# A change to a kernel

A Trainium2 kernel in raw Bass. Each change is traced through the code before it is run; then its result is given, and at the end why.

## The inputs

From the reference program:

~~~python
D_MODEL = 1024
BATCH = 1
SEQ = 512
DEPTH = 2
GRID_W = 64
CTX_LEN = 256
N_MIXERS = 2
NORM_EPS = 1e-6
MLA_HEADS = 8
QK_NOPE = 128
QK_ROPE = 64
V_DIM = 128
Q_LORA = 256
KV_LORA = 128
MLA_WIDTH = MLA_HEADS * V_DIM
MLA_IN_WIDTH = Q_LORA + KV_LORA + QK_ROPE + MLA_WIDTH
ROPE_AXIS_DIM = QK_ROPE // 2
ROPE_THETA = 10000.0
Q_BLOCK = 128
FOURIER_WIDTH = D_MODEL
FOURIER_GROUPS = 8
FOURIER_GROUP_DIM = FOURIER_WIDTH // FOURIER_GROUPS
N_MLA_LAYERS = (DEPTH + 1) // 2
N_FOURIER_LAYERS = DEPTH // 2
ADA_STD = 0.5 * D_MODEL ** -0.5
DEPTH_2 = 1
MOBA_HEADS = 8
MOBA_HEAD_DIM = 64
MOBA_BLOCK = 256
MOBA_TOPK = 3
MOBA_Q_CHUNK = 32
GLA_HEADS = 4
GLA_DK = D_MODEL // 2 // GLA_HEADS
GLA_DV = D_MODEL // GLA_HEADS
GLA_GATE_RANK = 16
GLA_GATE_TAU = 16.0
GLA_CHUNK = 64
T5_BUCKETS = 32
T5_MAX_DIST = 128
D_FF = 4 * D_MODEL
EPS = 1e-6
MOBA_WIDTH = MOBA_HEADS * MOBA_HEAD_DIM
GLA_K_WIDTH = GLA_HEADS * GLA_DK
GLA_V_WIDTH = GLA_HEADS * GLA_DV
D_IN = sum(IN_SPLIT_SIZES)
def setup_inputs(seed=0):
    out = dict(first_inputs(seed))
    for name, value in second_inputs(seed + 1).items():
        if name != "x":
            out[name + "_2"] = value
    return out
def setup_inputs(seed=0):
    import zlib
    import numpy as np
    out = dict(_drawn_inputs(seed))
    spreads = {}
    factors = {'ctx': 7.263,
     'norm_g': 8.0,
     'b_ada': 3.451,
     'mla_g_qa': 8.0,
     'mla_g_kva': 8.0,
     'moba_q_norm_g_2': 8.0,
     'moba_k_norm_g_2': 8.0,
     'gla_gate_bias_2': 4.037,
     'gla_out_norm_g_2': 3.493,
     't5_bias_2': 3.232}
    for name, (base, spread) in spreads.items():
        noise = np.random.default_rng([zlib.crc32(name.encode()), seed]).standard_normal(out[name].shape)
        drawn = base * np.exp(spread * noise) if base else spread * noise
        out[name] = jnp.asarray(drawn.astype(out[name].dtype))
    for name, factor in factors.items():
        out[name] = (out[name] * factor).astype(out[name].dtype)
    return out
~~~

## The kernel

This version passes the check below. Parts that the changes do not touch are left out, as marked.

~~~python
import math
from contextlib import ExitStack
import numpy as np
import concourse.bass as bass
from concourse import mybir
P = 128
T = 512
TC = 256
TK = T + TC
D = 1024
KC = D // P
TT = T // P
EPS = 1e-6
NEG = -1e30
# ... lines 15 to 20 left out
GRID_W = 64
GROUP = 128
HALF = T // 2
MH = 8
MD = 64
BUCKETS = 32
MAX_DIST = 128
TOEP = T + P
# ... lines 29 to 35 left out
A0, G1, HD, MO, FG, FZ, FO, MV, MK, MS, BM, GK, GG, BG, WO, FF = (
# ... lines 37 to 43 left out
def shape_constants():
# ... lines 45 to 53 left out
    row = np.repeat(np.arange(T // GRID_W), GRID_W).astype(np.float32)
    col = np.tile(np.arange(GRID_W), T // GRID_W).astype(np.float32)
    cos, sin = [], []
    for pos in (row, col):
# ... lines 58 to 72 left out
    d = T - 1 - np.arange(TOEP)
    exact = BUCKETS // 2
    large = exact + (np.log(np.maximum(d, 1).astype(np.float32) / np.float32(exact))
                     / np.float32(math.log(MAX_DIST / exact)) * np.float32(BUCKETS - exact)).astype(np.int32)
    bucket = np.where(d < exact, np.maximum(d, 0), np.minimum(large, BUCKETS - 1))
    out["bucket_hot"] = ((np.arange(BUCKETS)[:, None] == bucket[None, :]) & (d >= 0)).astype(np.float32)
    out["mask_row"] = np.tile(np.where(d >= 0, 0.0, NEG).astype(np.float32), (P, 1))
# ... lines 80 to 82 left out
        self.sem, self.base, self.k = sem, 0, 0
# ... lines 84 to 92 left out
def build(nc, d):
# ... lines 94 to 98 left out
    with ctx:
        KB = 1024
        BASE = 16512
        def at(name, kb, shape, dt=f32):
            return nc.alloc_sbuf_tensor_at(name, shape, dt, offset=BASE + int(kb * KB))
        def sem(name):
            return ctx.enter_context(nc.semaphore(name))
# ... lines 106 to 115 left out
        IDENT = at("ident", 152, [P, P])
        WT, KS = at("token_sums", 152.5, [P, 8, 2]), at("mk_head_sums", 152.5625, [P, TT, MH])
        WM, RT, EW = at("token_mix", 152.6875, [P, TT]), at("token_rstd", 152.71875, [P, TT]), at("token_eps", 152.75, [P, TT])
        QR = at("mq_rstd", 152.8125, [P, 4, TT, 2])
        ONES = at("ones", 153, [P, P])
# ... lines 121 to 125 left out
        CACT = at("c_act", 154.5625, [P, KC, 2])
# ... lines 127 to 134 left out
        RS = at("rstd", 156, [P, T])
        ACC = at("sq_sum", 158, [P, T])
        SQ = at("squares", 160, [P, 2, T])
        E = at("stage", 164, [P, 2, T])
# ... lines 139 to 162 stand in the diff
        RQ = at("cq_rstd", 146, [P, T])
        RKV = at("ckv_rstd", 140, [P, TK])
        CQH, CQL = at("cq_hi", 168, [P, 2, T], f32r), at("cq_lo", 172, [P, 2, T], f32r)
        CKH, CKL = at("ckv_hi", 176, [P, TK], f32r), at("ckv_lo", 179, [P, TK], f32r)
# ... lines 167 to 185 left out
        def m_slot(q):
            return slice(P * (q * (q + 1) // 2), P * ((q + 1) * (q + 2) // 2))
        BIAS = at("toeplitz_bias", 120, [P, MH, T])
# ... lines 189 to 227 left out
        PB = ctx.enter_context(nc.psum_tensor("psum", [P, 8 * T], f32))
        def bank(b, n=T, o=0):
            return PB[:, b * T + o:b * T + o + n]
# ... lines 231 to 242 left out
        def f(ap):
            return ap.bitcast(f32)
        raw_full = [sem(f"raw_full{s}") for s in range(2)]
        hi_done = sem("w_hi_done")
        lo_done = sem("w_lo_done")
        tile_done = sem("tile_done")
# ... lines 249 to 254 left out
        s_t5 = sem("t5_loaded")
        s_adaw = [sem("ada_loaded0"), sem("ada_loaded1")]
        ones_set = sem("ones_set")
        cols_t = sem("cols_transposed")
        cols_done = sem("cols_done")
        cact_done = sem("c_act_done")
# ... lines 261 to 271 stand in the diff
        bias_row = sem("bias_row_done")
        bias_out = sem("bias_stored")
        link_s = sem("vector_steps")
# ... lines 275 to 286 left out
        HALVES = (slice(0, HALF), slice(HALF, T))
# ... lines 288 to 324 left out
        toep = nc.dram_tensor("bias_scratch", (MH, P, TOEP), f32)
# ... lines 326 to 330 left out
        def tile_no(t0, i, j, per=4):
            return t0 + j if i is None else per * i + (t0 + j)
        def u_stage(c):
# ... lines 334 to 342 stand in the diff
            return AACC[(0, 1, 2, 0, 0, 2, 0, 1)[r]][:]
        def ada_source(r):
            return AD[0] if r == 0 else AL4 if r == 4 else AB[(r + 1) % 2]
# ... lines 346 to 352 left out
        def unit_out(j, u):
            if u == TURNED:
                return PB[:, 2 * T:2 * T + TK]
# ... lines 356 to 364 left out
        K_GAIN = slice(ROW["k_norm"], ROW["k_norm"] + 1)
# ... lines 366 to 374 left out
        def _(sp):
            def ada_weights(q):
                return d["w_ada"][q // 6, :, (q % 6) * T:(q % 6 + 1) * T].rearrange("(k p) n -> p k n", p=P)
            sp.dma_start(IDENT[:], d["identity"]).then_inc(s_const, 16)
            for n in range(2):
# ... lines 380 to 391 stand in the diff
                sp.dma_start(RAW[:, j % 2, :].rearrange("p (k n) -> p k n", k=k), src.rearrange("(k p) n -> p k n", p=P))\
                    .then_inc(raw_full[j % 2], 16)
            def key_rope_tile():
                sp.wait_ge(lo_done, 2)
                cols = RAW[:, 1, :].rearrange("p (k n) -> p k n", k=KC)
                src = d["mla_w_in"][:, 3 * P:3 * P + ROPE].rearrange("(k p) n -> p k n", p=P)
                sp.dma_start(cols[:, :, 0:ROPE], src).then_inc(kv_raw[1], 16)
                sp.dma_start(cols[:, :, ROPE:P], src).then_inc(raw_full[1], 16)
            def load(t0, n, w, c0):
                if n == 1:
                    for j in range(4):
                        load_tile(t0, None, j, w[:, c0 + j * P:c0 + (j + 1) * P], KC)
                else:
                    with sp.Fori(0, n) as i:
                        for j in range(4):
                            load_tile(t0, i, j, w[:, bass.ds(4 * P * i + (c0 + j * P), P)], KC)
# ... lines 408 to 431 stand in the diff
            gate_tile(3)
            sp.wait_ge(tile_done, 4)
            gate_load(2)
# ... lines 435 to 439 left out
            def head_weights(h):
                sp.wait_ge(lo_done, HD + h - 1)
# ... lines 442 to 451 left out
            def out_tile(j):
                load_tile(MO + j - j % 4, None, j % 4, d["mla_w_out"][:, j * P:(j + 1) * P], KC)
# ... lines 454 to 473 left out
            mw, kw, vw = MH * MD, GH * DK, GH * DV
            sp.wait_ge(f_lo, KC)
            sp.wait_ge(bias_out, 16)
            sp.dma_start(BIAS[:], bass.AP(toep, P - 1, [[TOEP - 1, P], [P * TOEP, MH], [1, T]])).then_inc(s_bias, 16)
            for t0, c0 in ((MV, 2 * mw), (MK, mw)):
                for j in range(4):
                    load_tile(t0, None, j, w[2 * P * j:2 * P * (j + 1), c0:c0 + T], 2)
            gates = 3 * mw + 2 * kw + vw + RANK + vw
            for n in range(12):
                c0 = P * n if n < 4 else gates + P * (n - 4)
                load_tile(MS + n - n % 4, None, n % 4, w[:, c0:c0 + P], KC)
            for j in range(4):
                load_tile(BM, None, j, d["w_branch_moba_2"][:, 2 * P * j:2 * P * (j + 1)], 4)
            sp.wait_ge(o_lo, HEADS + MH)
# ... lines 488 to 492 left out
            with sp.Fori(0, 2) as i:
                for j in range(4):
                    load_tile(GK, i, j, w[:, bass.ds(2 * P * i + (3 * mw + kw * (j // 2) + P * (j % 2)), P)], KC, 12)
                for j in range(4):
                    load_tile(GK + 4, i, j, w[:, bass.ds(2 * DV * i + (3 * mw + 2 * kw + P * j), P)], KC, 12)
                for j in range(4):
                    load_tile(GK + 8, i, j, w[:, bass.ds(2 * DV * i + (low + RANK + P * j), P)], KC, 12)
# ... lines 500 to 502 left out
            def quarter(i):
                for b in range(8):
                    c = slice(D * 3 + P * b, D * 3 + P * (b + 1)) if i is None else bass.ds(D * i + P * b, P)
                    load_tile(FF + 48 * (i is None) + (b // 4) * 4, i, b % 4, d["w_up_2"][:, c], KC, 16)
                for b in range(8):
                    r = slice(D * 3, D * 4) if i is None else bass.ds(D * i, D)
                    load_tile(FF + 48 * (i is None) + 8 + (b // 4) * 4, i, b % 4, d["w_down_2"][r, P * b:P * (b + 1)], KC, 16)
# ... lines 510 to 513 left out
            for m in range(2 * TT):
                sp.wait_ge(out_c, m + 1)
                half = slice((m // TT) * T, (m // TT + 1) * T)
                sp.dma_start(d["out"][(m % TT) * P:(m % TT + 1) * P, half], OUT[:, m % TT, half]).then_inc(out_s, 16)
            sp.wait_ge(out_s, 16 * 2 * TT)
        @block.gpsimd
        def _(pool):
            def split_lo(t0, i, j, per=4):
                pool.wait_ge(hi_done, tile_no(t0 + 1, i, j, per))
                pool.tensor_tensor(WL[:, j, :], RAW[:, j % 2, :], f(WH[:, j, :]), ALU.subtract).then_inc(lo_done, 1)
# ... lines 524 to 527 left out
            def add_square(n, c, slot):
                pool.wait_ge(norm["sq"], so_far(n, "sq") + c + 1)
                pool.wait_ge(norm["acc"], so_far(n, "acc") + c + 2)
                pool.tensor_tensor(ACC[:], ACC[:], SQ[:, slot, :], ALU.add).then_inc(norm["acc"], 1)
# ... lines 532 to 538 left out
            def head_lo(h):
                pool.wait_ge(hi_done, HD + h + 1)
                pool.tensor_tensor(WL[:, h % 4, 0:768], RAW[:, h % 2, 0:768], f(WH[:, h % 4, 0:768]), ALU.subtract).then_inc(lo_done, 1)
# ... lines 542 to 546 left out
            def add_half_square(n, cols):
                pool.wait_ge(norm["sq"], n + 1)
                pool.wait_ge(norm["acc"], n + 2)
                pool.tensor_tensor(ACC[:, cols], ACC[:, cols], SQ[:, n % 2, cols], ALU.add).then_inc(norm["acc"], 1)
# ... lines 551 to 567 left out
            pool.wait_ge(ada_mm, ADA0 + 8)
            clear_sum(1)
            pool.memset(ACC2[:], 0.0).then_inc(s2_acc, 1)
            with pool.Fori(0, 2) as i:
                for j in range(4):
# ... lines 573 to 575 left out
                    pool.tensor_tensor(ACC2[:], ACC2[:], E[:, j % 2, :], ALU.add).then_inc(s2_acc, 1)
# ... lines 577 to 613 left out
        def _(act):
            def split_hi(t0, i, j, per=4):
                act.wait_ge(raw_full[j % 2], raw_count(t0, i, j, per))
                act.activation(WH[:, j, :], RAW[:, j % 2, :], ACT.Copy).then_inc(hi_done, 1)
# ... lines 618 to 626 left out
            def x_copy(c):
                act.wait_ge(x_t, c + 1)
                act.activation(HT[:, c, :], bank(c % 6), ACT.Copy).then_inc(x_copied, 1)
            for c in range(4):
                x_copy(c)
# ... lines 632 to 639 stand in the diff
            act.wait_ge(s_x[1], 16)
            for m in range(TT):
                if m >= 1:
                    act.wait_ge(row_ss, m)
                act.activation(JUNK[:], XTOK[:, m, :], ACT.Square, accum_out=RSC[:, m:m + 1]).then_inc(row_ss, 1)
# ... lines 645 to 668 stand in the diff
                act.activation(JUNK[:], CTOK[:, m, :], ACT.Square, accum_out=RSC[:, TT + m:TT + m + 1]).then_inc(row_ss, 1)
            act.wait_ge(row_ss, 7)
# ... lines 671 to 677 stand in the diff
            act.wait_ge(kv_raw[1], 16)
            split_hi(A0, None, 3)
            for c in range(KC):
                act.wait_ge(u0_e, KC + c + 1)
                act.activation(UCH[:, c, :], E[:, c % 2, 0:TC], ACT.Copy).then_inc(u0_hi, 1)
            for j in range(4):
# ... lines 684 to 687 left out
                elif j == 2:
# ... lines 689 to 695 left out
                split_hi(G1, None, j)
# ... lines 697 to 706 left out
            for r in range(7):
                act.wait_ge(tile_done, G1 + r + 1)
                act.activation(SG[:, r, :], bank(r % 4), ACT.Silu)
                if r < 4:
                    split_hi(G1 + 4, None, r)
# ... lines 712 to 717 left out
                elif r == 3:
                    act.wait_ge(a_n, 2)
                    act.activation(CQH[:], CQ[:], ACT.Copy).then_inc(a_hi, 1)
                elif r == 4:
                    act.wait_ge(a_n, 3)
                    act.activation(CKH[:], CK[:], ACT.Copy).then_inc(a_hi, 1)
            def unit(j, u):
                par, out = j % 2, unit_out(j, u)
                if u == ROPED:
                    act.wait_ge(un_e, j // 2 + 1)
                    rows = slice(ROPE * par, ROPE * (par + 1))
# ... lines 729 to 733 left out
                elif u == NOPED:
                    act.activation(QNH[:, par, :], out, ACT.Copy).then_inc(un_hi, 1)
                elif u == K_LAT:
                    act.activation(KNH[par][:, TC:TK], out, ACT.Copy).then_inc(un_hi, 1)
                elif u == K_CTX:
# ... lines 739 to 741 left out
            def exps(j, q):
                n = 4 * j + q
                act.wait_ge(s_max, n + 1)
                act.activation(PA[:, q % 2, :], PB[:, (4 + 2 * (q % 2)) * T:(4 + 2 * (q % 2)) * T + TK], ACT.Exp,
                               bias=NMAX[:, q % 2:q % 2 + 1], accum_out=PSUM_[:, q % 2:q % 2 + 1]).then_inc(s_exp, 1)
            def turned(j, q):
                n = 4 * j + q
                act.wait_ge(t_mm, n + 1)
                act.activation(PTH[:, :, q * P:(q + 1) * P], PB[:, 2 * T:2 * T + TK].rearrange("p (k n) -> p k n", n=P),
# ... lines 751 to 841 left out
            with act.Fori(0, 2) as i:
# ... lines 843 to 850 left out
                def a_in(j):
                    act.wait_ge(d_mm, 4 * i + (j + 1))
                    act.activation(AH[:, j % 2, :], PB[:, 4 * T:6 * T], ACT.Copy).then_inc(d_hi, 1)
# ... lines 854 to 997 left out
            with act.Fori(0, 2) as i:
# ... lines 999 to 1050 left out
                def out_gate(j):
                    act.wait_ge(tile_done, tile_no(GK + 9, i, j, 12))
                    act.activation(SG[:, 4 * i + j, :], bank(gate_out_bank(j)), ACT.Silu).then_inc(y_s, 1)
                    split_hi(GK + 12, i, j, 12)
# ... lines 1055 to 1081 left out
            with act.Fori(0, 2) as i:
                for j in range(4):
                    act.wait_ge(tile_done, tile_no(GG + 1, i, j))
                    act.activation(GSIG[:, 4 * i + j, :], bank(4 + j), ACT.Sigmoid).then_inc(gg_s, 1)
                    split_hi(GG + 4, i, j)
            with act.Fori(0, 2) as i:
                for j in range(4):
                    c = 4 * i + j
                    act.wait_ge(tile_done, tile_no(BG + 1, i, j))
                    split_hi(BG + 4, i, j)
                    act.wait_ge(x_e, c + 1)
                    act.activation(UH[:, c, :], E[:, j % 2, :], ACT.Copy).then_inc(x_hi, 1)
            with act.Fori(0, 2) as i:
                for j in range(4):
# ... lines 1096 to 1101 left out
                    split_hi(WO + 4, i, j)
            root(2, 4)
            def quarter(i):
                t0 = FF + 48 * (i is None)
                at8 = lambda k: 24 + k if i is None else 8 * i + k
                for b in range(8):
# ... lines 1108 to 1112 left out
                    split_hi(t0 + (b // 4) * 4 + 4, i, j, 16)
# ... lines 1114 to 1116 left out
                for b in range(8 if i is not None else 4):
                    j = b % 4
                    act.wait_ge(tile_done, tile_no(t0 + 8 + (b // 4) * 4 + 1, i, j, 16))
                    split_hi(t0 + (b // 4) * 4 + 12, i, j, 16)
# ... lines 1121 to 1127 left out
        def _(v):
            steps = Steps(link_s)
            def link(ins):
                ins.then_inc(link_s, 1)
                steps.k += 1
                v.wait_ge(link_s, steps.now())
            v.memset(ONES[:], 1.0).then_inc(ones_set, 1)
            v.memset(EPST[:], EPS).then_inc(ones_set, 1)
            v.memset(RSC[:], 0.0).then_inc(ones_set, 1)
# ... lines 1137 to 1159 stand in the diff
                two = lambda ap: ap.rearrange("p (g c) -> p g c", c=KC)[:, :, chunks]
                part = bank(7, 32).rearrange("p (g c n) -> p g c n", g=2, n=2)[:, :, chunks, :]
                bias = two(COLS[:, b0:b0 + 16])
                v.tensor_tensor(two(ADAL[0][:, 0:16]), part[:, :, :, 0], bias, ALU.add)
                link(v.tensor_tensor(two(ADAC[:]), part[:, :, :, 1], bias, ALU.add))
                scales, weights = slice(KC + 4 * half, KC + 4 * half + 4), COLS[:, g0 + 4 * half:g0 + 4 * half + 4]
                v.scalar_tensor_tensor(MULL[0][:, chunks], ADAL[0][:, scales], 1.0, weights, ALU.add, ALU.mult)
                v.scalar_tensor_tensor(MULC[:, chunks], ADAC[:, scales], 1.0, weights, ALU.add, ALU.mult).then_inc(mod_done, 1)
                v.wait_ge(mod_done, half + 1)
# ... lines 1169 to 1182 stand in the diff
                first_modulation(half)
                lat_e(4 * half)
                lat_e(4 * half + 1)
                for c in range(4 * half, 4 * half + 4):
                    if c < 4 * half + 2:
# ... lines 1188 to 1191 left out
            def ctx_e(c):
                v.wait_ge(xn_t, c + 1)
                if c >= 2:
                    v.wait_ge(u0_lo, KC + c - 1)
                v.tensor_scalar(E[:, c % 2, 0:TC], turned_ctx(c), MULC[:, c:c + 1], ADAC[:, c:c + 1], ALU.mult, ALU.add).then_inc(u0_e, 1)
            def ctx_lo(c):
                v.wait_ge(u0_hi, KC + c + 1)
                v.tensor_tensor(UCL[:, c, :], E[:, c % 2, 0:TC], f(UCH[:, c, :]), ALU.subtract).then_inc(u0_lo, 1)
# ... lines 1200 to 1206 left out
            def rotate(out, src, tmp):
                v.tensor_tensor(out, src, COS[:], ALU.mult)
                link(v.stream_shuffle(tmp, src, swap))
                link(v.tensor_tensor(tmp, tmp, SIN[:], ALU.mult))
                return v.tensor_tensor(out, out, tmp, ALU.add)
            link(v.tensor_scalar(QGAIN[:], COLS[:, ROW["q_norm"]:ROW["q_norm"] + 1], MD ** -0.5, None, ALU.mult))
            link(v.tensor_scalar(COLS[:, ROW["g_qa"]:ROW["g_qa"] + 2], COLS[:, ROW["g_qa"]:ROW["g_qa"] + 2], MLA_SCALE, None, ALU.mult))
            def modulation(r, k0=0, k1=KC):
                if k0 == 0:
                    v.wait_ge(s_adaw[r % 2], 16 * (1 + r // 2 + 1))
                    if r == 3:
                        v.wait_ge(ada_mm, ADA0 + 1)
# ... lines 1219 to 1222 left out
                for k in range(k0, k1):
                    into = acc if k == KC - 1 else part
                    if k:
                        ins = v.scalar_tensor_tensor(into, w[:, k, :], CACT[:, k, 0:1], part, ALU.mult, ALU.add)
                    else:
                        ins = v.tensor_scalar(into, w[:, k, :], CACT[:, k, 0:1], None, ALU.mult)
                    if k < KC - 1:
                        link(ins)
# ... lines 1231 to 1240 left out
            link(v.reciprocal(RQ[:], RQ[:]))
# ... lines 1242 to 1245 left out
            link(v.reciprocal(RKV[:], RKV[:]))
# ... lines 1247 to 1251 left out
            def unit(j, u):
# ... lines 1253 to 1256 left out
                elif u == NOPED:
                    v.tensor_tensor(QNL[:, par, :], out, f(QNH[:, par, :]), ALU.subtract).then_inc(un_lo, 1)
                elif u == ROPED:
                    hi, lo = slice(ROPE * par, ROPE * (par + 1)), slice(ROPE * (1 - par), ROPE * (2 - par))
                    v.tensor_tensor(QPS[lo, par, :], QPF[hi, :], f(QPS[hi, par, :]), ALU.subtract).then_inc(un_lo, 1)
                elif u == K_LAT:
                    v.tensor_tensor(KNL[par][:, TC:TK], out, f(KNH[par][:, TC:TK]), ALU.subtract).then_inc(un_lo, 1)
                elif u == K_CTX:
# ... lines 1265 to 1277 left out
            def top(j, q):
                n, par = 4 * j + q, q % 2
                v.wait_ge(s_mm, n + 1)
                v.reduce_max(NMAX[:, par:par + 1], PB[:, (4 + 2 * par) * T:(4 + 2 * par) * T + TK], AX, negate=True).then_inc(s_max, 1)
# ... lines 1282 to 1296 left out
            v.wait_ge(ada_mm, ADA0 + 4)
# ... lines 1298 to 1349 left out
            def attention_added(c, out, cols):
                v.scalar_tensor_tensor(HT[:, c, cols], out, ADAL[0][:, 16 + c:17 + c], HT[:, c, cols], ALU.mult, ALU.add).then_inc(norm["h"], 1)
# ... lines 1352 to 1360 left out
            def half_lo(h, c):
                n = KC * h + c
                v.wait_ge(norm["hi"], n + 1)
                v.scalar_tensor_tensor(UL[:, c, HALVES[h]], norm_stage(h, c), ADAL[1][:, c:c + 1], f(UH[:, c, HALVES[h]]),
                                       ALU.add, ALU.subtract).then_inc(norm["lo"], 1)
# ... lines 1366 to 1373 left out
            for c in range(4, KC):
                v.wait_ge(mo_half, c - 3)
                attention_added(c, bank(c - 4, HALF), HALVES[0])
                if c == 6:
                    v.wait_ge(ada_mm, ADA0 + 6)
# ... lines 1379 to 1404 left out
            v.wait_ge(ada_mm, ADA0 + 8)
            link(v.tensor_tensor(ADAL[1][:, 16:24], mod[:, 24:32, 0], COLS[:, b0 + 40:b0 + 48], ALU.add))
            with v.Fori(0, 2) as i:
# ... lines 1408 to 1415 left out
                def a_in(j):
                    v.wait_ge(d_hi, 4 * i + (j + 1))
                    v.tensor_tensor(AL[:, j % 2, :], PB[:, 4 * T:6 * T], f(AH[:, j % 2, :]), ALU.subtract).then_inc(d_lo, 1)
# ... lines 1419 to 1454 left out
            v.tensor_scalar(EW[:], WM[:], EPS / D, EPS ** 3, ALU.mult, ALU.add).then_inc(s2_mix, 1)
# ... lines 1456 to 1460 left out
            v.scalar_tensor_tensor(RS[:], RS[:], EPS, bank(2), ALU.mult, ALU.add).then_inc(s2_mix, 1)
            rstd(1)
            for c in range(KC + 1):
                if c < KC:
                    if c >= 2:
                        v.wait_ge(u0_lo, 2 * KC + c - 1)
                    v.scalar_tensor_tensor(E[:, c % 2, :], HT[:, c, :], MULC[:, c:c + 1], RS[:], ALU.mult, ALU.mult).then_inc(u0_e, 1)
                if c >= 1:
                    m = c - 1
                    v.wait_ge(u0_hi, 2 * KC + c)
                    v.tensor_tensor(UL[:, m, :], E[:, m % 2, :], f(UH[:, m, :]), ALU.subtract).then_inc(u0_lo, 1)
# ... lines 1472 to 1483 left out
            def key_normed(m):
# ... lines 1485 to 1487 left out
                v.tensor_tensor(KT[:, m, :].rearrange(heads, d=MD), bank(m).rearrange(heads, d=MD),
                                KS[:, m, :].unsqueeze(2).to_broadcast([P, MH, MD]), ALU.mult).then_inc(k_n, 1)
# ... lines 1490 to 1578 left out
            for h in range(GH):
                v.wait_ge(l_up, h + 1)
                v.tensor_scalar(MN[:, h, :], bank(h), COLS[:, gb + h:gb + h + 1], 0.0, ALU.add, ALU.min).then_inc(l_min, 1)
# ... lines 1582 to 1584 left out
            for h in range(GH):
                v.tensor_tensor_scan(BT[:, h, :], RST[:], MN[:, h, :], 0.0, ALU.mult, ALU.add).then_inc(b_done, 1)
            v.wait_ge(s_mask, 128)
            with v.Fori(0, 2) as i:
                steps.loop(i, 2 * 7)
                def operands(hh):
# ... lines 1591 to 1595 left out
                    v.tensor_tensor(QS[:, :, 2, :], QS[:, :, 1, :], ends[:, :, 0:1].to_broadcast([P, TT, CH]), ALU.mult).then_inc(g_e, 1)
# ... lines 1597 to 1608 left out
                    v.tensor_tensor(KST[hh][:, :, 1, :], KST[hh][:, :, 0, :], ends[:, :, 1:2].to_broadcast([P, TT, CH]), ALU.mult).then_inc(kd_e, 1)
# ... lines 1610 to 1630 left out
                def states(hh):
# ... lines 1632 to 1635 left out
                    for c in range(1, TT - 1):
                        link(ins)
                        ins = v.scalar_tensor_tensor(SALL[:, c, :], SALL[:, c - 1, :], BDEC[:, hh, c:c + 1], kv_bank(hh, c), ALU.mult, ALU.add)
# ... lines 1639 to 1673 left out
            with v.Fori(0, 2) as i:
                steps.loop(i, 4)
                for j in range(4):
# ... lines 1677 to 1679 left out
                    link(v.tensor_tensor(E[:, j % 2, :], bank(j), GSIG[:, c, :], ALU.mult))
                    v.tensor_tensor(E[:, j % 2, :], E[:, j % 2, :], MX[:, c, :], ALU.add).then_inc(x_e, 1)
# ... lines 1682 to 1684 left out
            with v.Fori(0, 2) as i:
                for j in range(4):
                    c = 4 * i + j
                    v.wait_ge(tile_done, tile_no(WO + 1, i, j))
                    v.tensor_tensor(HT[:, c, :], bank(j), HT[:, c, :], ALU.add).then_inc(norm["h"], 1)
# ... lines 1690 to 1693 left out
            link(v.tensor_tensor(RS[:], RS[:], RS[:], ALU.mult))
            def quarter(i):
                t0 = FF + 48 * (i is None)
                at8 = lambda k: 24 + k if i is None else 8 * i + k
                for b in range(8):
                    v.wait_ge(f_r, at8(b + 1))
                    link(v.tensor_tensor(SQ[:, b % 2, :], E[:, b % 2, :], E[:, b % 2, :], ALU.mult))
                    v.wait_ge(f_sq, at8(b + 1))
                    v.tensor_tensor(UL[:, b, :], SQ[:, b % 2, :], f(UH[:, b, :]), ALU.subtract).then_inc(f_ylo, 1)
                for b in range(8):
                    v.wait_ge(tile_done, tile_no(t0 + 8 + (b // 4) * 4 + 1, i, b % 4, 16))
                    link(v.tensor_tensor(FTMP[:, b % 2, :], bank(b % 4), RS[:], ALU.mult))
                    v.tensor_tensor(HT[:, b, :], FTMP[:, b % 2, :], HT[:, b, :], ALU.add).then_inc(f_h, 1)
# ... lines 1707 to 1714 left out
        def _(pe):
# ... lines 1716 to 1721 left out
            def product(t, j, xh, xl, n=KC, ready=None, before=0, out=None):
                pe.wait_ge(lo_done, t + 1)
# ... lines 1724 to 1733 left out
            for _ in range(18):
                pe.matmul(bank(6, P), ONES[:], ONES[:], start=True, stop=True)
            pe.wait_ge(s_const, 16)
            def turn_x(c, m0, m1):
                if c >= 6:
                    pe.wait_ge(x_copied, c - 5)
                for m in range(m0, m1):
                    mm = pe.transpose(bank(c % 6, P, m * P), XTOK[:, m, c * P:(c + 1) * P], IDENT[:])
# ... lines 1742 to 1750 left out
            pe.transpose(bank(7, NROWS), VROWS[:], IDENT[0:NROWS, 0:NROWS]).then_inc(cols_t, 1)
# ... lines 1752 to 1755 left out
            def ada(q, k0=0, k1=KC):
                if k0 == 0:
                    pe.wait_ge(s_adaq[q], 16)
# ... lines 1759 to 1802 stand in the diff
                if c >= 2:
                    pe.wait_ge(u0_e, KC + c - 1)
                for m in range(TC // P):
                    mm = pe.transpose(turned_ctx(c)[:, m * P:(m + 1) * P], CTOK[:, m, c * P:(c + 1) * P], IDENT[:])
# ... lines 1807 to 1829 stand in the diff
                    mm = three(bank(2 + j, TC), wsl(WH, j, k), wsl(WL, j, k), UCH[:, k, :], UCL[:, k, :], k == 0, k == KC - 1)
                mm.then_inc(tile_done, 1)
                if j == 2:
                    for n in range(2):
                        pe.wait_ge(a_sq, n + 1)
                        pe.matmul(bank(6), ONES[:], SQ[:, n, :], start=n == 0, stop=n == 1).then_inc(a_ss, 1)
            pe.wait_ge(a_sq, 3)
            pe.matmul(bank(4, TC, TC), ONES[:], SQ[:, 1, 0:TC], start=True, stop=True).then_inc(a_ss, 1)
            def lat_key_sums():
                pe.wait_ge(a_sq, 4)
                pe.wait_ge(a_sqrt, 1)
                pe.matmul(bank(6), ONES[:], SQ[:, 0, :], start=True, stop=True).then_inc(a_ss, 1)
            def modulation(r):
                pe.wait_ge(ada_used, r + 1)
                for b in range(4):
                    mm = pe.matmul(bank(5, 2, 2 * (4 * r + b)), ada_sum(r)[:, b * P:(b + 1) * P], ONES[:, 0:2], start=True, stop=True)
                mm.then_inc(ada_mm, 1)
# ... lines 1847 to 1856 left out
            def unit(j, u):
                if u == TURNED:
                    pe.wait_ge(lo_done, HD + 4)
                    for k in range(TK // P):
                        mm = pe.transpose(unit_out(j, u)[:, k * P:(k + 1) * P], CK[:, k * P:(k + 1) * P], IDENT[:])
                    mm.then_inc(un_mm, 1)
                    return
                pe.wait_ge(lo_done, HD + j + 1)
                if u == NOPED and j and j % 2 == 0:
                    pe.wait_ge(un_raw, j // 2)
                elif u == K_CTX and j:
                    pe.wait_ge(un_lo, unit_no(j, NOPED))
                elif u == K_LAT and j >= 2:
# ... lines 1870 to 1876 left out
                elif u == K_LAT:
# ... lines 1878 to 1881 left out
            def scores(j, q):
# ... lines 1883 to 1887 left out
                s = slice(q * P, (q + 1) * P)
                for b, (k0, k1) in enumerate(((0, T), (T, TK))):
                    out = bank(4 + 2 * par + b, k1 - k0)
                    three(out, QNH[:, j % 2, s], QNL[:, j % 2, s], KNH[j % 2][:, k0:k1], KNL[j % 2][:, k0:k1], True, False)
                    pe.matmul(out, QPS[:, j % 2, s], KPH[:, k0:k1], start=False, stop=False)
                    mm = pe.matmul(out, QPS[:, j % 2, s], KPL[:, k0:k1], start=False, stop=True)
                mm.then_inc(s_mm, 1)
            def turn(j, q):
# ... lines 1896 to 1898 left out
                for k in range(TK // P):
                    mm = pe.transpose(bank(2, P, k * P), PA[:, q % 2, k * P:(k + 1) * P], IDENT[:])
                mm.then_inc(t_mm, 1)
            def weigh(j, q0=0, q1=4):
# ... lines 1903 to 1905 left out
                s = slice(q0 * P, q1 * P)
# ... lines 1907 to 1917 left out
            pe.wait_ge(lo_done, G1 + 8)
# ... lines 1919 to 1952 left out
            for j in range(4):
                pe.wait_ge(lo_done, MO + j + 1)
# ... lines 1955 to 1961 left out
            def half_sums(h):
                pe.wait_ge(norm["acc"], 2 + 4 + 4 * (h + 1))
                pe.matmul(bank(3, HALF), ONES[:], ACC[:, HALVES[h]], start=True, stop=True).then_inc(norm["ss"], 1)
# ... lines 1965 to 1971 left out
            for j in range(4):
                pe.wait_ge(lo_done, MO + 4 + j + 1)
# ... lines 1974 to 1983 left out
            def sums(n, b):
                pe.wait_ge(norm["acc"], so_far(n, "acc") + KC + 2)
                pe.matmul(bank(b), ONES[:], ACC[:], start=True, stop=True).then_inc(norm["ss"], 1)
            for j in range(4):
                pe.wait_ge(lo_done, FG + j + 1)
# ... lines 1989 to 2038 left out
            def rows_tile(t, j, b, ready=None):
                pe.wait_ge(lo_done, t + j + 1)
# ... lines 2041 to 2058 left out
            pe.matmul(bank(2), ONES[:], ACC2[:], start=True, stop=True).then_inc(s2_ss, 1)
# ... lines 2060 to 2064 left out
            def tile(n, b, k0=0, k1=KC):
                if k0 == 0:
                    pe.wait_ge(lo_done, MS + n + 1)
# ... lines 2068 to 2078 left out
            pe.wait_ge(u0_lo, 3 * KC)
# ... lines 2080 to 2151 left out
            def branch(j):
                pe.wait_ge(lo_done, BM + j + 1)
# ... lines 2154 to 2158 left out
            pe.wait_ge(o_lo, HEADS + MH)
# ... lines 2160 to 2174 left out
            with pe.Fori(0, 2) as i:
# ... lines 2176 to 2222 left out
                def out_gate(j, k0=0, k1=KC):
                    if k0 == 0:
                        pe.wait_ge(lo_done, tile_no(GK + 9, i, j, 12))
# ... lines 2226 to 2237 left out
                for hh in range(2):
                    pe.wait_ge(lo_done, tile_no(GK + 6 + 2 * hh, i, 0, 12))
# ... lines 2240 to 2277 left out
            def result(half):
                pe.wait_ge(f_h, 3 * KC + 4 * (half + 1))
# ... lines 2280 to 2331 left out
~~~

## The check

Each version is built for the chip and then run in the instruction-level simulator with its race detector on. The run must end, and the outputs must be finite and agree with the reference within bounds. A version can fail by a data race, a semaphore race, a deadlock, NaN or inf, wrong values, a read of memory that it has not written, or a refusal by the build. The simulator fills memory that was never written with NaN and refuses most reads of bytes that still belong to an earlier tile.

## Change 1, to the kernel above

~~~diff
--- before.py
+++ after.py
@@ -139,24 +139,19 @@
         UCH = at("uc_hi", 88, [P, KC, TC], f32r)
         UCL = at("uc_lo", 96, [P, KC, TC], f32r)
         DIAG = at("rstd_diag", 160, [P, TT, P])
-        AROW = [at(f"ada_row{n}", 164 - 2 * n, [2, T]) for n in range(2)]
-        AROW += [at("ada_row2", 166, [4, T]), at("ada_row3", 204, [2, T])]
         XTOK = at("x_tok", 104, [P, TT, D])
         AD = [at("ada_w0", 120, [P, KC, T]), at("ada_w1", 136, [P, KC, T])]
         AB = [at("ada_back0", 104, [P, KC, T]), at("ada_back1", 88, [P, KC, T])]
         AL4 = at("ada_late", 168, [P, KC, T])
         AQ = [AD[0], AD[1], at("ada_w2", 32, [P, KC, T]), AB[1]]
         AACC = [at("ada_sum0", 156, [P, T]), at("ada_sum1", 158, [P, T]), at("ada_sum2", 204, [P, T])]
-        QHI, QLOW = at("ada_second_hi", 120, [P, KC, T], f32r), at("ada_second_lo", 136, [P, KC, T], f32r)
-        CSPLIT, SEL4 = at("c_act_split", 155.875, [P, KC, 4], f32r), at("row_pairs", 154.625, [4, 2])
         VROWS = at("vec_rows", 168, [NROWS, P])
         JUNK = at("junk", 170, [P, D])
         CTOK = at("ctx_tok", 174, [P, TC // P, D])
-        HOT = at("bucket_hot_sb", 184, [BUCKETS, TOEP])
-        MROW = at("mask_row_sb", 187, [P, TOEP])
+        HOT = at("bucket_hot_sb", 184, [BUCKETS + 1, TOEP])
         BROW = at("bias_row", 190, [P, TOEP])
         T5 = at("t5", 193, [BUCKETS, MH])
-        T5R = at("t5_spread", 193.125, [BUCKETS, P])
+        T5R = at("t5_spread", 193.125, [BUCKETS + 1, P])
         CQ = at("cq", 136, [P, 2, T])
         CK = at("ckv", 148, [P, TK])
         KP = at("kp", 143, [P, TK])
@@ -261,11 +256,10 @@
         ada_mm = sem("ada_multiplied")
         s_adaq, ada_used = [s_adaw[0], s_adaw[1], sem("ada_loaded2"), sem("ada_loaded3")], sem("ada_used")
         x_t = sem("x_transposed")
-        x_copied = sem("x_copied_then_quarter_hi")
+        x_copied = sem("x_copied")
         row_ss = sem("row_sums")
         x_scaled = sem("ctx_scaled")
-        diag_done, rs_mm, mod_done = sem("rstd_diag_then_quarter_lo"), sem("rstd_spread"), sem("mod0_done")
-        ada_row = sem("ada_rows_copied")
+        diag_done, rs_mm, mod_done = sem("rstd_diag"), sem("rstd_spread"), sem("mod0_done")
         xn_t = sem("xn_transposed")
         u0_e, u0_hi, u0_lo = sem("u0_e"), sem("u0_hi"), sem("u0_lo")
         bias_mm = sem("bias_mm")
@@ -334,9 +328,7 @@
             return bank(4 + c % 3)
         def turned_ctx(c):
             return bank(6 + c % 2, TC)
-        ADA0 = 6
-        def ada_row_bank(q):
-            return bank(6 if q < 2 else 2)
+        ADA0 = 4
         def ada_columns(q):
             return bank(7, 8, 8 * q)
         def ada_sum(r):
@@ -380,12 +372,6 @@
                 sp.dma_start(XTOK[:, 2 * n:2 * n + 2, :], d["x"][2 * P * n:2 * P * (n + 1), :].rearrange("(m p) n -> p m n", p=P)).then_inc(s_x[n], 16)
             for n, loaded in enumerate((s_adaq[0], s_first)):
                 sp.dma_start(AQ[0][:, 4 * n:4 * n + 4, :], ada_weights(0)[:, 4 * n:4 * n + 4, :]).then_inc(loaded, 16)
-            sp.dma_start(AQ[2][:], ada_weights(2)).then_inc(s_adaq[2], 16)
-            sp.dma_start(T5[:], d["t5_bias_2"]).then_inc(s_t5, 16)
-            sp.dma_start(HOT[:], d["bucket_hot"]).then_inc(s_t5, 16)
-            sp.dma_start(MROW[:], d["mask_row"]).then_inc(s_t5, 16)
-            for q in (1, 3):
-                sp.dma_start(AQ[q][:], ada_weights(q)).then_inc(s_adaq[q], 16)
             def load_tile(t0, i, j, src, k, per=4):
                 if t0 or j >= 2:
                     sp.wait_ge(lo_done, tile_no(t0 - 1, i, j, per))
@@ -408,24 +394,31 @@
             def gate_tile(r):
                 c0 = QL + KVL + ROPE + r * P
                 load_tile(G1 + r - r % 4, None, r % 4, d["mla_w_in"][:, c0:c0 + P], KC)
+            sp.dma_start(T5[:], d["t5_bias_2"]).then_inc(s_t5, 16)
+            sp.dma_start(HOT[0:BUCKETS, :], d["bucket_hot"]).then_inc(s_t5, 16)
+            sp.dma_start(HOT[BUCKETS:BUCKETS + 1, :], d["mask_row"][0:1, :]).then_inc(s_t5, 16)
             load_tile(A0, None, 0, d["mla_w_in"][:, 0:P], KC)
+            sp.dma_start(AQ[2][:], ada_weights(2)).then_inc(s_adaq[2], 16)
             load_tile(A0, None, 1, d["mla_w_in"][:, P:2 * P], KC)
+            sp.dma_start(AQ[1][:], ada_weights(1)).then_inc(s_adaq[1], 16)
+            load_tile(A0, None, 2, d["mla_w_in"][:, 2 * P:3 * P], KC)
+            sp.dma_start(AQ[3][:], ada_weights(3)).then_inc(s_adaq[3], 16)
             sp.dma_start(CTOK[:], d["ctx"].rearrange("(m p) n -> p m n", p=P)).then_inc(s_ctx, 16)
             sp.dma_start(COS[:], d["rope_cos"]).then_inc(s_mask, 16)
             sp.dma_start(SIN[:], d["rope_sin"]).then_inc(s_mask, 16)
             sp.dma_start(HPICK[:], d["head_pick"]).then_inc(s_mask, 16)
             def gate_load(r):
                 sp.dma_start(ada_source(r)[:], ada_weights(4 + r)).then_inc(s_adaw[r % 2], 16)
-            load_tile(A0, None, 2, d["mla_w_in"][:, 2 * P:3 * P], KC)
-            sp.wait_ge(ada_mm, 4)
+            sp.wait_ge(ada_mm, 1)
             gate_load(0)
             key_rope_tile()
             sp.wait_ge(row_ss, TT + 1)
             sp.wait_ge(x_t, KC)
+            sp.wait_ge(ada_mm, 3)
             gate_load(1)
             gate_tile(0)
             gate_tile(1)
-            sp.wait_ge(bias_row, 2)
+            sp.wait_ge(bias_row, 3)
             sp.dma_start(toep.ap().rearrange("h (a b) t -> (h a) b t", b=MH), BROW[:].unsqueeze(1).to_broadcast([P, MH, TOEP]))\
                 .then_inc(bias_out, 16)
             gate_tile(2)
@@ -632,8 +625,6 @@
             act.wait_ge(cols_done, 1)
             for n in range(2):
                 act.activation(CACT[:, :, n], COLS[:, 8 * n:8 * n + 8], ACT.Silu).then_inc(cact_done, 1)
-            act.wait_ge(cact_done, 2)
-            act.activation(CSPLIT[:, :, 0:2], CACT[:], ACT.Copy).then_inc(cact_done, 1)
             for c in range(4, KC):
                 x_copy(c)
             act.wait_ge(s_x[0], 16)
@@ -645,24 +636,14 @@
             act.wait_ge(row_ss, TT)
             act.wait_ge(ones_set, 3)
             act.activation(RSC[:, 0:TT], RSC[:, 0:TT], ACT.Sqrt, scale=1.0 / D, bias=EPST[:]).then_inc(row_ss, 1)
-            def ada_row_copy(n, q, done):
-                act.wait_ge(ada_mm, done)
-                act.activation(AROW[n][:], ada_row_bank(q)[0:4 if q == 1 else 2, :], ACT.Copy).then_inc(ada_row, 1)
-            ada_row_copy(0, 0, 1)
-            ada_row_copy(1, 2, 2)
-            act.wait_ge(s_adaq[1], 16)
-            for n in range(4):
-                act.activation(QHI[:, 2 * n:2 * n + 2, :], AQ[1][:, 2 * n:2 * n + 2, :], ACT.Copy).then_inc(x_copied, 1)
             def lat_hi(c):
                 act.wait_ge(u0_e, c + 1)
                 act.activation(UH[:, c, :], u_stage(c), ACT.Identity, bias=ADAL[0][:, c:c + 1]).then_inc(u0_hi, 1)
-            ada_row_copy(2, 1, 4)
-            split_hi(A0, None, 0)
+            for j in range(2):
+                split_hi(A0, None, j)
             for c in range(4):
                 lat_hi(c)
-                if c == 0:
-                    split_hi(A0, None, 1)
-            ada_row_copy(3, 3, 5)
+            split_hi(A0, None, 2)
             act.wait_ge(s_ctx, 16)
             for m in range(TC // P):
                 act.wait_ge(row_ss, TT + 1 + m)
@@ -671,7 +652,6 @@
             act.activation(RSC[:, TT:6], RSC[:, TT:6], ACT.Sqrt, scale=1.0 / D, bias=EPST[:]).then_inc(row_ss, 1)
             for c in range(4, KC):
                 lat_hi(c)
-            split_hi(A0, None, 2)
             act.wait_ge(row_ss, 9)
             for m in range(TC // P):
                 act.activation(CTOK[:, m, :], CTOK[:, m, :], ACT.Copy, scale=RSC[:, TT + m:TT + m + 1]).then_inc(x_scaled, 1)
@@ -1137,23 +1117,17 @@
             v.wait_ge(cols_t, 1)
             v.tensor_copy(COLS[:, 0:NROWS], bank(7, NROWS)).then_inc(cols_done, 1)
             v.wait_ge(cols_done, 1)
+            v.wait_ge(s_t5, 48)
+            v.memset(T5R[BUCKETS:BUCKETS + 1, :], 1.0).then_inc(bias_row, 1)
+            v.tensor_copy(T5R[0:BUCKETS, :].rearrange("b (h a) -> b h a", h=MH), T5[:].unsqueeze(2).to_broadcast([BUCKETS, MH, P // MH]))\
+                .then_inc(bias_row, 1)
+            v.wait_ge(bias_mm, 1)
+            v.tensor_copy(BROW[:], PB[:, 0:TOEP]).then_inc(bias_row, 1)
             v.wait_ge(row_ss, TT + 1)
             link(v.reciprocal(RSC[:, 0:TT], RSC[:, 0:TT]))
             v.wait_ge(s_const, 16)
             for m in range(TT):
                 v.tensor_scalar(DIAG[:, m, :], IDENT[:], RSC[:, m:m + 1], None, ALU.mult).then_inc(diag_done, 1)
-            link(v.tensor_tensor(SEL4[:], IDENT[0:4, 0:2], IDENT[0:4, 2:4], ALU.add))
-            v.wait_ge(cact_done, 3)
-            v.tensor_tensor(CSPLIT[:, :, 2:4], CACT[:], f(CSPLIT[:, :, 0:2]), ALU.subtract).then_inc(cact_done, 1)
-            v.wait_ge(s_t5, 48)
-            v.tensor_copy(T5R[:].rearrange("b (h a) -> b h a", h=MH), T5[:].unsqueeze(2).to_broadcast([BUCKETS, MH, P // MH]))\
-                .then_inc(bias_row, 1)
-            for n in range(4):
-                v.wait_ge(x_copied, KC + n + 1)
-                k = slice(2 * n, 2 * n + 2)
-                v.tensor_tensor(QLOW[:, k, :], AQ[1][:, k, :], f(QHI[:, k, :]), ALU.subtract).then_inc(diag_done, 1)
-            v.wait_ge(bias_mm, 1)
-            v.tensor_tensor(BROW[:], PB[:, 0:TOEP], MROW[:], ALU.add).then_inc(bias_row, 1)
             b0, g0 = ROW["b_ada"], ROW["norm_g"]
             def first_modulation(half):
                 chunks = slice(4 * half, 4 * half + 4)
@@ -1169,14 +1143,12 @@
             def lat_e(c):
                 if c >= 3:
                     v.wait_ge(u0_lo, c - 2)
-                elif c == 2:
-                    v.wait_ge(ada_row, 3)
                 v.scalar_tensor_tensor(u_stage(c), HT[:, c, :], MULL[0][:, c:c + 1], bank(3), ALU.mult, ALU.mult).then_inc(u0_e, 1)
             def lat_lo(c):
                 v.wait_ge(u0_hi, c + 1)
                 v.scalar_tensor_tensor(UL[:, c, :], u_stage(c), ADAL[0][:, c:c + 1], f(UH[:, c, :]), ALU.add, ALU.subtract).then_inc(u0_lo, 1)
             for half in range(2):
-                v.wait_ge(ada_mm, ADA0 if half else 3)
+                v.wait_ge(ada_mm, ADA0 if half else 2)
                 if half == 0:
                     v.wait_ge(rs_mm, 1)
                     v.wait_ge(x_copied, KC)
@@ -1759,44 +1731,25 @@
                 for k in range(k0, k1):
                     if q == 0 and k == 4:
                         pe.wait_ge(s_first, 16)
-                    mm = pe.matmul(ada_row_bank(q)[0:2, :], CACT[:, k, :], AQ[q][:, k, :], start=k == 0, stop=k == KC - 1)
+                    for b in range(4):
+                        mm = pe.matmul(ada_columns(q)[:, 2 * b:2 * b + 2], AQ[q][:, k, b * P:(b + 1) * P], CACT[:, k, :],
+                                       start=k == 0 and b == 0, stop=k == KC - 1 and b == 3)
                 if k1 == KC:
                     mm.then_inc(ada_mm, 1)
-            def turn_row(n, q):
-                pe.wait_ge(ada_row, n + 1)
-                for b in range(4):
-                    out, row = ada_columns(q)[:, 2 * b:2 * b + 2], AROW[n][:, b * P:(b + 1) * P]
-                    if q == 1:
-                        mm = pe.matmul(out, row, SEL4[:], start=True, stop=True)
-                    else:
-                        mm = pe.transpose(out, row, IDENT[0:2, 0:2])
-                return mm
             pe.wait_ge(cact_done, 2)
-            pe.wait_ge(x_copied, KC)
             ada(0)
             pe.wait_ge(x_copied, KC)
-            ada(2)
+            pe.wait_ge(bias_row, 2)
+            pe.matmul(bank(0), T5R[:], HOT[:, 0:T], start=True, stop=True)
+            pe.matmul(bank(1, P), T5R[:], HOT[:, T:TOEP], start=True, stop=True).then_inc(bias_mm, 1)
+            for _ in range(16):
+                pe.matmul(bank(6, P), ONES[:], ONES[:], start=True, stop=True)
+            ada(2, 0, 4)
             pe.wait_ge(diag_done, TT)
             for m in range(TT):
                 mm = pe.matmul(bank(3, P, m * P), ONES[:], DIAG[:, m, :], start=True, stop=True)
             mm.then_inc(rs_mm, 1)
-            turn_row(0, 0)
-            pe.wait_ge(bias_row, 1)
-            pe.matmul(bank(0), T5R[:], HOT[:, 0:T], start=True, stop=True)
-            pe.matmul(bank(1, P), T5R[:], HOT[:, T:TOEP], start=True, stop=True).then_inc(bias_mm, 1)
-            turn_row(1, 2).then_inc(ada_mm, 1)
-            pe.wait_ge(cact_done, 4)
-            for k in range(KC):
-                pe.wait_ge(x_copied, KC + k // 2 + 1)
-                pe.matmul(ada_row_bank(1)[0:4, :], CSPLIT[:, k, :], QHI[:, k, :], start=k == 0, stop=False)
-            for k in range(KC):
-                pe.wait_ge(diag_done, TT + k // 2 + 1)
-                mm = pe.matmul(ada_row_bank(1)[0:2, :], CSPLIT[:, k, 0:2], QLOW[:, k, :], start=False, stop=k == KC - 1)
-            mm.then_inc(ada_mm, 1)
-            ada(3)
-            def last_columns():
-                turn_row(2, 1)
-                turn_row(3, 3).then_inc(ada_mm, 1)
+            ada(2, 4, KC)
             def turn_ctx(c):
                 if c == 0:
                     pe.wait_ge(x_scaled, 2)
@@ -1807,23 +1760,30 @@
                 mm.then_inc(xn_t, 1)
             def lat_step(j, k):
                 return three(bank(j), wsl(WH, j, k), wsl(WL, j, k), UH[:, k, :], UL[:, k, :], k == 0, k == KC - 1)
+            def lat_steps(k0, k1):
+                for k in range(k0, k1):
+                    pe.wait_ge(u0_lo, k + 1)
+                    for j in range(2):
+                        mm = lat_step(j, k)
+                        if k == KC - 1:
+                            mm.then_inc(tile_done, 1)
             pe.wait_ge(lo_done, 2)
-            pe.wait_ge(bias_row, 2)
+            pe.wait_ge(bias_row, 3)
+            lat_steps(0, 2)
+            pe.wait_ge(mod_done, 1)
+            ada(1)
+            lat_steps(2, 4)
+            ada(3)
+            pe.wait_ge(lo_done, 3)
+            for k in range(4):
+                lat_step(2, k)
+            lat_steps(4, KC)
+            for k in range(4, KC):
+                lat_step(2, k)
+            pe.wait_ge(lo_done, 4)
             for k in range(KC):
-                pe.wait_ge(u0_lo, k + 1)
-                for j in range(2):
-                    mm = lat_step(j, k)
-                    if k == KC - 1:
-                        mm.then_inc(tile_done, 1)
-                if k == 0:
-                    pe.wait_ge(mod_done, 1)
-                    last_columns()
-            for j in range(2, 4):
-                pe.wait_ge(lo_done, j + 1)
-                for k in range(KC):
-                    mm = lat_step(j, k)
-                    if j == 3:
-                        turn_ctx(k)
+                lat_step(3, k)
+                turn_ctx(k)
             for j in range(2, 4):
                 for k in range(KC):
                     pe.wait_ge(u0_lo, KC + k + 1)
~~~

### Trace

1. The diff, hunk by hunk.
 - Buffers: AROW, QHI, QLOW, CSPLIT, SEL4 and MROW go. HOT and T5R become 33 partitions.
 - Semaphores: `ada_row` goes; `x_copied` and `diag_done` lose their second use. ADA0 goes from 6 to 4, and `ada_row_bank` goes.
 - SP: the order of the T5, HOT and AQ loads changes. `gate_load(0)` waits on `ada_mm` 1, `gate_load(1)` adds `ada_mm` 3, and the bias store waits on `bias_row` 3.
 - ACT: the CSPLIT, QHI and row copies go, and the A0 splits move.
 - Vector: the bias row moves before DIAG, and the mask add becomes a copy. The `ada_row` wait goes; the first half waits on `ada_mm` 2.
 - PE: `ada` writes bank 7 columns directly and is spread among `lat_steps`; the bias matmul contracts 33 rows.

2. Bias operands. SP writes `HOT[0:BUCKETS, :]` and row 32 from `mask_row[0:1]`; with T5 that is 3 × 16 = 48, and vector waits `s_t5` 48. T5R row 32 is a memset of 1.0 starting at partition 32, rows 0 to 31 a copy, so `bias_row` is 2 when all 33 rows exist. PE waits 2, and its vector-side wait for 48 covers HOT too. Every byte of both operands is written before the read.

3. Bias values. Output column t is t5[bucket] + 1.0 × mask. For d < 0 the hot column is zero, giving -1e30; elsewhere the mask adds 0. HOT is 640 × 4 = 2560 bytes, 184 to 186.5 KB, short of BROW at 190; T5R is 512 bytes. All mask rows are equal by `np.tile`, so row 0 suffices.

4. Banks 0 and 1. Transposes of x use `bank(c % 6)`, read by ACT; PE waits `x_copied` KC = 8 before the bias matmul. Vector reads them after `bias_mm` 1, and PE waits `bias_row` 3 before `lat_steps`. Order is closed both ways. Can vector's earlier `bias_mm` wait form a cycle with DIAG? PE reaches the bias matmul with `cact_done` 2, `x_copied` 8 and `bias_row` 2, none of which needs DIAG. No cycle.

5. Written bits in bank 7. `start=k == 0 and b == 0`: for q=0, k=0, b=0 clears the bank's bits; b=1..3 at k=0 find clear bits and overwrite; k=1..7 add; stop at k=7, b=3. The Trainium skill's PSUM page describes exactly this idiom, disjoint columns with one first_mm. q=2 clears the bits of q=0, but q=0 is complete and its data stays. `ada(2, 0, 4)` and `ada(2, 4, KC)` have only bank 3 matmuls between them, so its partial sum keeps its bits.

6. Layout. `ada_columns(q)` is columns 8q to 8q+7, a pair per block. `part` reads (g, c, n): g=0 chunks 0..3 are q=0, chunks 4..7 q=1; g=1 are q=2 and q=3. Half 0 needs q=0 and q=2, and `ada_mm` 2 follows the PE order 0, 2, 1, 3. Half 1 needs 4, equal to the new ADA0.

7. Bank 7 collisions. COLS is read before `cols_done`, which leads through CACT to `cact_done` 2, awaited before `ada(0)`. Half 0 reads after `ada_mm` 2, and PE writes bank 7 next in `ada(1)` after `mod_done` 1, incremented behind the linked reads. Half 1 reads after 4. The next bank 7 write is `turn_ctx(1)`, after `lat_steps(4, KC)` has waited `u0_lo` 8, which needs half 1. PE and vector stay apart.

8. Bank 6 warm-up matmuls write results nobody reads; vector first writes that bank in `lat_e(2)`, after `rs_mm` 1, a later PE increment. Bank 3: rstd is written after `diag_done` 4, and `lat_step(3, 0)` overwrites it only after `u0_lo` 8, hence after `lat_e(7)`. Bank 2: x copies are done. Groups in banks 0, 1 and 2 interleave but have separate banks.

9. Progress of the latent steps. `lat_steps(0, 2)` needs `u0_lo` 2, from half 0 with q=0 and q=2. Then `ada(1)`, steps 2 and 3 (`u0_lo` 4), `ada(3)`, `lo_done` 3, steps 4 to 7. Half 1 waits `ada_mm` 4, reached before step 4. `lo_done` 3 needs ACT's `split_hi(A0, None, 2)`, after `lat_hi(3)`, needing only half 0. Tile 2's load waits `lo_done` 1, from ACT's early splits. `lo_done` 4 needs `key_rope_tile`, which waits `lo_done` 2. ACT reaches that split without `xn_t`. No cycle appears.

10. Could SP stall a needed load? AQ[3], CTOK and the key rope tile are all issued before `sp.wait_ge(ada_mm, 3)`. The gate tiles after it are not needed by `ada(1)`. Clear.

11. Semaphore sharing. `s_adaq[0]` and `s_adaq[1]` are `s_adaw[0]` and `s_adaw[1]`. Could `gate_load(1)` meet the PE wait for 16 in `ada(1)`? It is issued after `ada_mm` 3, the completion of `ada(1)`. `gate_load(0)` follows `ada_mm` 1, after q=0. `modulation(0)` waits 32, its own load included. Both close.

12. SBUF overlaps. AD[0] at 120 is reloaded after `ada(0)`. AB[0] at 104 lies on XTOK; `x_t` 8 and `row_ss` 5 order it. AQ[1] at 136 lies under CQ, CK and KP, which follow the projections and so `ada(1)`. AQ[3] at 88 lies under UCH/UCL, whose writers wait for `u0_e` and `u0_hi` past KC, after `turn_ctx` and `ada(3)`. The removed `ada_row` 3 wait in `lat_e(2)` guarded row staging that no longer exists.

13. AQ[2] at 32 to 48 KB. Its neighbours' declarations are left out. If it were UL, `lat_lo(0)` follows `ada_mm` 2 and so its last read. If it were WH or WL, the earlier `split_hi(A0, None, 0)`, no longer behind an `ada_mm` wait, would race. The deciding line is not printed, so no fault can be shown. Tile order in `hi_done` and `lo_done` stays 0, 1, 2, 3.

14. Weighing. No certain fault emerged. The riskiest new access is `ada(1)` writing bank 7 beside vector's modulation read, closed by `pe.wait_ge(mod_done, 1)`; the shared load semaphore is closed by `sp.wait_ge(ada_mm, 3)`. The unprinted neighbour of AQ[2] leaves a residual chance of a data race. The forecast is a pass.

Verdict before the run: it passes the check (chance of passing: 82 in 100).

### Result

The version passed the check.

## Why change 1 passed

A near version failed with a semaphore race:

~~~text
SemaphoreRace: PE (I-5750) waits for semaphore $114 ada_loaded1 >= 16, which can be met by SP (I-228) (incremented it to 16) and also by SP (I-243) (incremented it to 32): on hardware the wait may pass after either.
~~~

From that version to this one:

~~~diff
--- before.py
+++ after.py
@@ -415,4 +415,5 @@
             sp.wait_ge(row_ss, TT + 1)
             sp.wait_ge(x_t, KC)
+            sp.wait_ge(ada_mm, 3)
             gate_load(1)
             gate_tile(0)
~~~

The place most easily broken is the load semaphore that two uses share. `s_adaq` reuses `s_adaw[1]` (`ada_loaded1`), so the load of `AQ[1]` raises it to 16 and `gate_load(1)` raises it to 32. The old kernel waited for 16 on ACT, with `act.wait_ge(s_adaq[1], 16)`. In this change the PE waits for 16 at the start of `ada(1)`, late in its program, behind `lat_steps(0, 2)` and `mod_done` 1.

In the near version SP issued `gate_load(1)` after `ada_mm` 1, `row_ss` 5 and `x_t` 8. None of these shows that `ada(1)` has begun, or that the load of `AQ[1]` has completed. The message says this: PE's wait `ada_loaded1 >= 16` could be met by SP (I-228) and also by SP (I-243), which by the counts 16 and 32 are those two loads.

The one added line, `sp.wait_ge(ada_mm, 3)`, closes it. PE runs the quarters in the order 0, 2, 1, 3, each adding 1, so 3 means `ada(1)` has ended and its wait is past. The old kernel had `sp.wait_ge(ada_mm, 4)` before `gate_load(0)`, which covered both gate loads.

The deciding rule is that an increment which a wait did not count, but which could meet it in place of a counted one, must be ordered after that wait or after the increments that the wait counted; the message shows it broken. The Trainium skill's DMA page gives the chip's reason: two DMAs in flight on one semaphore can fill its count before the first has landed. The chip was not run.

The trace in hindsight. Step 11 decided it: it asked whether `gate_load(1)` could meet the PE wait for 16 and closed it with `ada_mm` 3, which the near version's message confirms. Step 14 ranked the bank 7 read first and this semaphore second; both were closed by printed lines, `pe.wait_ge(mod_done, 1)` and `sp.wait_ge(ada_mm, 3)`.

Step 13 rested on left-out declarations near `AQ[2]` at 32; the pass settles that no race was reported there in the simulator. Steps 9 and 10 found no cycle, and the run ended.

To carry over. When a change moves a consumer's wait to another engine or to a later place and two loads share its semaphore, check that the second load is issued only after a signal that the consumer has passed the first wait, or that the first load has completed; here that signal is the third `ada_mm` increment, counted in the order in which PE runs the quarters.
